# A change to a kernel

A Trainium2 kernel in raw Bass. Each change is traced through the code before it is run; then its result is given, and at the end why.

## The inputs

From the reference program:

~~~python
D_MODEL = 1024
BATCH = 1
SEQ = 256
DEPTH = 2
GRID_W = 64
CTX_LEN = 256
HEAD_DIM = 64
ATTN_WIDTH = D_MODEL // 2
N_Q_HEADS = ATTN_WIDTH // HEAD_DIM
N_KV_HEADS = N_Q_HEADS // 4
GQA_GROUP = N_Q_HEADS // N_KV_HEADS
KV_WIDTH = N_KV_HEADS * HEAD_DIM
POOL_WINDOWS = (2, 4, 8, 16)
N_POOL_GROUPS = len(POOL_WINDOWS)
POOL_WIDTH = D_MODEL // 4
POOL_GROUP = POOL_WIDTH // N_POOL_GROUPS
N_FOURIER_GROUPS = 4
FOURIER_WIDTH = D_MODEL // 4
FOURIER_GROUP = FOURIER_WIDTH // N_FOURIER_GROUPS
MIX_WIDTH = ATTN_WIDTH + POOL_WIDTH + FOURIER_WIDTH
Q_END = ATTN_WIDTH
K_END = Q_END + KV_WIDTH
KV_END = K_END + KV_WIDTH
POOL_END = KV_END + POOL_WIDTH
IN_WIDTH = POOL_END + FOURIER_WIDTH
D_FF = -(-8 * D_MODEL // (3 * 256)) * 256
Q_BLOCK = 128
ROPE_THETA = 10000.0
EPS = 1e-6
DEPTH_2 = 1
D_MIX = D_MODEL
D_ATT = D_MIX // 2
ATT_HEAD_DIM = 64
ATT_HEADS = D_ATT // ATT_HEAD_DIM
D_MLSTM = D_MIX - D_ATT
MLSTM_HEADS = 4
MLSTM_HEAD_DIM = D_MLSTM // MLSTM_HEADS
def setup_inputs(seed=0):
    out = dict(first_inputs(seed))
    for name, value in second_inputs(seed + 1).items():
        if name != "x":
            out[name + "_2"] = value
    return out
def setup_inputs(seed=0):
    import zlib
    import numpy as np
    out = dict(_drawn_inputs(seed))
    spreads = {}
    factors = {'b_ada': 2.732,
     'g_mix': 4.772,
     'g_ffn': 2.847,
     'q_gain': 8.0,
     'k_gain': 8.0,
     'pool_scale': 6.508,
     'b_ada_2': 3.596,
     'norm1_g_2': 8.0,
     'conv_b_2': 64.0,
     'attn_out_g_2': 8.0,
     'mlstm_out_g_2': 8.0,
     'norm2_g_2': 8.0,
     'b_rg_2': 8.0,
     'b_re_2': 34.337,
     'norm_f_g_2': 8.755}
    for name, (base, spread) in spreads.items():
        noise = np.random.default_rng([zlib.crc32(name.encode()), seed]).standard_normal(out[name].shape)
        drawn = base * np.exp(spread * noise) if base else spread * noise
        out[name] = jnp.asarray(drawn.astype(out[name].dtype))
    for name, factor in factors.items():
        out[name] = (out[name] * factor).astype(out[name].dtype)
    return out
~~~

## The kernel

This version passes the check below. Parts that the changes do not touch are left out, as marked.

~~~python
import numpy as np
import concourse.bass as bass
from concourse import mybir
F32 = mybir.dt.float32
F32R = mybir.dt.float32r
BF16 = mybir.dt.bfloat16
I32 = mybir.dt.int32
U32 = mybir.dt.uint32
ALU = mybir.AluOpType
ACT = mybir.ActivationFunctionType
AX = mybir.AxisListType
D = 1024
KT = 8
NEG = -1.0e30
EPS = 1e-6
HALF = 11
# ... lines 17 to 23 left out
V_N1, V_N2, V_NF, V_CW, V_CB, V_AG, V_MG = 56, 64, 72, 80, 112, 120, 124
# ... lines 25 to 27 left out
S_ID, S_BD, S_COS, S_SIN = 0, 128, 256, 512
S_END = 768
B_R2, B_TRI, B_TRIT, B_SLT, B_IOTA, B_FREQ, B_MOD, B_PICK, B_PMOD = 0, 128, 384, 512, 640, 896, 897, 1025, 1281
B_END = 1282
def constants():
# ... lines 33 to 78 left out
    res[:, S_COS:S_SIN] = np.cos(ang)
    res[:, S_SIN:S_END] = np.sin(ang)
# ... lines 81 to 86 stand in the diff
    two[:, B_IOTA:B_FREQ] = np.arange(256)
    two[:, B_PMOD] = i % CAP
# ... lines 89 to 95 left out
KB = 1024
BASE = 16512
SLOTS = 8
# ... lines 99 to 101 left out
        self.slot, self.landed, self.fill, self.used, self.after = slot, landed, fill, None, None
class Ring:
    def __init__(self, n):
        self.n, self.i, self.held, self.counts, self.inside, self.loads = n, 0, set(), [0] * n, [None] * n, []
    def plan(self, fill, hold=False, parts=1):
        while self.i % self.n in self.held:
            self.i += 1
        k = self.i % self.n
        self.i += 1
        if hold:
            self.held.add(k)
        self.counts[k] += 16 * parts
        load = Load(k, self.counts[k], fill)
        load.after, self.inside[k] = self.inside[k], load
        self.loads.append(load)
        return load
class Tile:
    def __init__(self, parts, n, N, pair=None):
        self.parts, self.n, self.N, self.out, self.pair, self.bank, self.after = parts, n, N, None, pair, None, None
def fm(ap, k):
    return ap.rearrange("p (k n) -> p k n", k=k)
def block_program(nc, A):
    def sem(name):
        return nc.alloc_semaphore(name)
    def at(name, shape, dt, off):
        return nc.alloc_sbuf_tensor_at(name, shape, dt, offset=BASE + off)
    oX, oH, oG, oR, oZ, oS, oW = 0, 16 * KB, 48 * KB, 92 * KB, 156 * KB, 176 * KB, 176 * KB + 9888
    o2 = oG + 16 * KB
    XT = at("XT", [128, KT, 512], F32, oX)
    HH = at("HH", [128, KT, 512], F32R, oH)
    HL = at("HL", [128, KT, 512], F32R, oH + 16 * KB)
    GH = at("GH", [128, HALF, 512], F32R, oG)
    GL = at("GL", [128, HALF, 512], F32R, oG + 22 * KB)
    R = [at(f"R{i}", [128, 2048], F32, oR + 8 * KB * i) for i in range(SLOTS)]
    WH = [at(f"WH{i}", [128, HALF, 128], F32R, oW + i * 11264) for i in range(2)]
    WL = [at(f"WL{i}", [128, HALF, 128], F32R, oW + i * 11264 + 5632) for i in range(2)]
    QT = at("QT", [128, 4, 512], F32, oZ)
# ... lines 139 to 141 left out
    RES = at("RES", [128, S_END], F32, oS)
    ONES = at("ONES", [128, 128], F32, oS + 3072)
    VEC = at("VEC", [128, 304], F32, oS + 3584)
# ... lines 145 to 147 left out
    ST = at("ST", [128, 48], F32, oS + 8640)
    EB = at("EB", [128, 8], F32, oS + 8832)
# ... lines 150 to 152 left out
    ZT = [at(f"ZT{i}", [128, 512], F32, oG + 2 * KB * i) for i in range(3)]
    HSQ = [at(f"HSQ{q}", [128, 512], F32, oG + 6 * KB + 2 * KB * q) for q in range(5)]
    RSQ = at("RSQ", [128, 512], F32, oG + 22 * KB)
    RSK = at("RSK", [32, 512], F32, oG + 24 * KB)
# ... lines 157 to 163 left out
    M2H = at("M2H", [128, 8, 256], F32R, oG)
    M2L = at("M2L", [128, 8, 256], F32R, oG + 8 * KB)
    QKM = at("QKM", [128, 8, 259], F32, o2)
    QK2 = at("QK2", [128, 8, 256], F32, o2 + 8320)
# ... lines 168 to 174 stand in the diff
    POSI = at("POSI", [128, 256], I32, oZ + 11 * KB)
    QA = at("QA", [128, 4, 256], F32, oZ)
# ... lines 177 to 179 left out
    OM = at("OM", [128, 4, 256], F32, oZ + 16 * KB)
    ZU = [XT[:, 0, 256:512], at("ZU1", [128, 256], F32, oG + 2 * KB)[:, :]]
# ... lines 182 to 187 stand in the diff
    QW = at("QW", [128, 4, 128], F32, oZ + 8 * KB)
    KW = at("KW", [128, 4, 128], F32, oZ + 10 * KB)
    CN = at("CN", [128, 4, 129], F32, oG + 4 * KB)
    HN = at("HN", [128, 4, 2, 128], F32, oG + 12 * KB)
    DN = at("DN", [128, 4, 256], F32, o2)
    JK = XT[:, 0, 256:512]
    AO = [XT[:, 1 + p, 256:512] for p in range(4)]
# ... lines 195 to 209 left out
    SLOT = [at(f"SLOT{i}", [128, 2, 256], F32, oH + 16 * KB + 2 * KB * i) for i in range(2)]
    SB_T = [at(f"SBT{i}", [128, 256], F32, oH + 20 * KB + KB * i) for i in range(3)]
    U = [at(f"U{i}", [128, 256], F32, oH + 23 * KB + KB * i) for i in range(2)]
# ... lines 213 to 219 stand in the diff
    OUT = at("OUT", [128, 2, 1024], F32, oR + 24 * KB)
    PS = [nc.alloc_psum_tensor(f"ps{i}", [128, 512], F32) for i in range(8)]
    ident = RES[:, S_ID:S_BD]
    bd = RES[:, S_BD:S_COS]
# ... lines 224 to 227 left out
    d_res, d_vec, d_wp, d_two, d_wr, d_out = (sem(n) for n in ("d_res", "d_vec", "d_wp", "d_two", "d_wr", "d_out"))
# ... lines 229 to 232 left out
    s_wh, s_wl, s_mm, s_xr = (sem(n) for n in ("s_wh", "s_wl", "s_mm", "s_xr"))
    s_evi, s_ztr, s_z = (sem(n) for n in ("s_evi", "s_ztr", "s_z"))
    s_hsq, s_hnm, s_hln, s_hex, s_hnd, s_rp, s_rope = (
        sem(n) for n in ("s_hsq", "s_hnm", "s_hln", "s_hex", "s_hnd", "s_rp", "s_rope"))
    s_sco, s_max, s_ex, s_rcp, s_nrm, s_tn, s_pt, s_pv = (
# ... lines 238 to 240 left out
    s_tab, s_cs, s_cv, s_cvs, s_gt, s_ao, s_m2h, s_m2l, s_mla, s_mld, s_mlp = (
        sem(n) for n in ("s_tab", "s_cs", "s_cv", "s_cvs", "s_gt", "s_ao", "s_m2h", "s_m2l", "s_mla", "s_mld", "s_mlp"))
    s_rtp, s_rta, s_rtd, s_zero, s_close, s_g2, s_rs, d_nf = (
        sem(n) for n in ("s_rtp", "s_rta", "s_rtd", "s_zero", "s_close", "s_g2", "s_rs", "d_nf"))
    s_mc, s_mn, s_num, s_hq, s_hr, s_hf, s_mt = (sem(n) for n in ("s_mc", "s_mn", "s_num", "s_hq", "s_hr", "s_hf", "s_mt"))
    s_cvt, s_warm, s_wd = sem("s_cvt"), sem("s_warm"), sem("s_wd")
    s_kq, s_hbc, s_hpk = sem("s_kq"), sem("s_hbc"), sem("s_hpk")
    s_ints, s_join, s_fsq, s_fr, s_fo = (sem(n) for n in ("s_ints", "s_join", "s_fsq", "s_fr", "s_fo"))
    ring = Ring(SLOTS)
# ... lines 250 to 269 left out
        return ring.plan(fill, parts=3)
# ... lines 271 to 282 left out
    def plan_tiles(src, cols, N, fill=0, each=8):
# ... lines 284 to 297 left out
        load = ring.plan(fill, parts=2)
        for x in range(2):
            tiles.append(Tile([(load, 128 * x, 8)], 128, N, pair=x))
        load.used = (s_wl, len(tiles))
    tok = [token_load("x"), token_load("ctx")]
    for load in tok:
        load.used = (s_xt, 8)
    plan_ada(8)
    consts, first_of = [], {}
    for i in range(2):
        N = 512 if i == 0 else 256
# ... lines 309 to 322 left out
        for load in consts[i]:
# ... lines 324 to 330 left out
        ring.held = set()
        for half in range(2):
# ... lines 333 to 344 left out
            for c in range(4):
                pair = [(down_load(A["w_down"][i], HALF * half + k0, kn, 256 * c), kn) for k0, kn in ((0, 6), (6, 5))]
                for j in range(2):
                    tiles.append(Tile([(load, 128 * j, kn) for load, kn in pair], 128, N))
# ... lines 349 to 359 stand in the diff
        if name == "g":
# ... lines 361 to 367 left out
        load.used = (s_wl, len(tiles))
# ... lines 369 to 375 stand in the diff
        for j in range(10):
            tiles[first_of["in", i] + j].out = (s_evi, 10 * i + j + 1)
    XR = {("out", 0): 0, ("down", 0, 0): 16, ("down", 0, 1): 32, ("out", 1): 48, ("down", 1, 0): 56, ("down", 1, 1): 64,
          "out2": 72}
    for key, n0 in XR.items():
# ... lines 381 to 405 left out
        tile.after = last_in.get(tile.bank)
# ... lines 407 to 409 left out
    def bank_of(t):
        return PS[tiles[t].bank]
    def rows(ap, pattern, **kw):
        return ap.rearrange(pattern, **kw)
    one, two = "(a p) -> a p", "l (a p) -> (l a) p"
# ... lines 415 to 428 left out
        for dst, src in vector_rows[odd::2]:
# ... lines 430 to 474 left out
        load, k = ada[a], a % 8
# ... lines 476 to 490 left out
        elif b in (5, 8):
# ... lines 492 to 504 left out
        which, c = b // 3, 16 * (b % 3)
        col = (V_BADA + 48 * which if which < 2 else V_BADA2) + c
        mod = MOD[:, which, c:c + 16, :].rearrange("p (g j) r -> p g j r", g=4)
        bias = VEC[:, col:col + 16].rearrange("p (g j) -> p g j", g=4).unsqueeze(3).to_broadcast([128, 4, 4, 3])
# ... lines 509 to 533 left out
    def pe_sum(e, n, k, N):
        e.wait_ge(s_sqd if k % 2 else s_sqa, 4 * n + k // 2 + 1)
        e.matmul(PS[5][:, 0:N], ONES[:, :], TMP[k % 4][:, 0:N], start=(k == 0), stop=(k == KT - 1)).then_inc(s_sum, 1)
# ... lines 537 to 546 left out
    def act_norm(e, n, N, pooled, cols, shift, dst=None):
# ... lines 548 to 564 left out
    def dve_norm(e, n, N, scale, split=True, t0=None):
# ... lines 566 to 599 left out
    IN_ROOMS = more_rooms("WI", oG + 22 * KB, oG + 30 * KB)
    GU_ROOMS = more_rooms("WG", oG + 14 * KB, oG + 36 * KB)
# ... lines 602 to 621 stand in the diff
            n_dve += 1
# ... lines 623 to 626 left out
    def views(t, k0, load, col, K, room):
# ... lines 628 to 631 left out
        if tile.pair is None:
            ncol = load_cols(load, K)
            return fm(R[load.slot][:, 0:K * ncol], K)[:, :, col:col + tile.n], room[:, k0:k0 + K, 0:tile.n]
# ... lines 635 to 640 stand in the diff
        e.wait_ge(d_ring[load.slot], load.landed)
        w, H = views(t, 0, load, col, K, room[t][0])
        e.tensor_copy(H, w).then_inc(s_wd, 1)
    def act_split(e, t):
        if t == first_third:
            e.wait_ge(*third.after.used)
        if room[t][2]:
            e.wait_ge(s_mm, room[t][2])
        k0 = 0
        for load, col, K in tiles[t].parts:
# ... lines 651 to 658 left out
        for load, col, K in tiles[t].parts:
# ... lines 660 to 671 left out
    bank_free = {}
    def pe_tile(e, t, xh, xl, ready, mid=None):
        tile, b = tiles[t], bank_of(t)
        n, N = tile.n, tile.N
# ... lines 676 to 713 left out
    def pe_linear(e, t0, n, xh, xl, ready, after=None, mid=None):
        for j in range(n):
            if t0 not in fours:
                pe_tile(e, t0 + j, xh, xl, ready if j == 0 else None)
            elif j == 0:
                pe_four(e, t0, xh, xl, ready)
            elif j >= 4:
                pe_tile(e, t0 + j, xh, xl, None, None if mid is None else lambda: mid(j))
            if after is not None:
                after(j)
    def linear(split, e, t0, n, after=None, begun=0, then=None):
        for t in range(t0 + begun, t0 + 1):
            split(e, t)
        done = max(begun, 1)
        for j in range(n):
# ... lines 729 to 741 stand in the diff
        linear(act_split, e, t0, n, after, begun, then)
    def dve_linear(e, t0, n, after=None, begun=0, then=None):
# ... lines 744 to 748 left out
    def dve_residual(e, t, key, i, j, gate, streams):
        e.wait_ge(s_mm, t + 1)
        for s in range(streams):
            sl = slice(256 * s, 256 * s + 256)
# ... lines 753 to 755 left out
    def late(j, add):
        if j:
            add(j - 1)
        if j == KT - 1:
            add(j)
# ... lines 761 to 763 left out
    def act_in(e, i, j):
        t = first_of["in", i] + j
        N = tiles[t].N
        e.wait_ge(s_mm, t + 1)
        if j == 0:
            dst = KTr[:, 0:N]
        elif j in ROW_OF:
# ... lines 771 to 773 left out
            dst = ZT[z % 3][:, 0:N]
        else:
            dst = QT[:, j - 2, 0:N]
# ... lines 777 to 797 left out
        src, n = head_job(i, q)
# ... lines 799 to 809 left out
        root, sums = (RSQ[:, 0:n], PS[4][:, 0:n]) if queries else (RSK[:, :], PS[5][0:32, :])
        c = 4 * i + 2 * queries
        e.wait_ge(s_hnm, 2 * i + 1 + queries)
        e.activation(root, sums, ACT.Ln, bias=EB[0:128 if queries else 32, 0:1], scale=1.0 / 64).then_inc(s_kq, 1)
        e.wait_ge(s_kq, c + 1)
        e.activation(root, root, ACT.Exp, scale=-0.5).then_inc(s_kq, 1)
# ... lines 816 to 839 left out
        src, n = head_job(i, q)
# ... lines 841 to 855 left out
    def dve_rope(e, r, dst, straight, turned, cos, sin, a):
        e.tensor_tensor(a[:, 0:256], turned, sin, ALU.mult).then_inc(s_rope, 1)
        e.tensor_tensor(dst, straight, cos, ALU.mult).then_inc(s_rope, 1)
        e.wait_ge(s_rope, 3 * r + 2)
        e.tensor_tensor(dst, dst, a[:, 0:256], ALU.add).then_inc(s_rope, 1)
# ... lines 861 to 1012 left out
        A, s = steps[x - 2]
# ... lines 1014 to 1089 left out
    def dve_divide2(e, s):
# ... lines 1091 to 1095 left out
        for g in range(2):
            v = 48 + 2 * s + g
            e.wait_ge(s_rcp, v + 1)
# ... lines 1099 to 1106 stand in the diff
            for j in range(a + 1):
                last = e.transpose(PS[6][:, 256 * g + 128 * j:256 * g + 128 * j + 128], P2[v % 4][:, 128 * j:128 * j + 128], ident)
            last.then_inc(s_tn, 1)
    def act_turned2(e, s):
# ... lines 1111 to 1114 left out
        for g in range(2):
            e.activation(PT2[g][:, 0:a + 1, 128 * a:128 * a + 128], PS[6][:, 256 * g:256 * g + n].rearrange("p (j n) -> p j n", n=128),
# ... lines 1117 to 1123 stand in the diff
            for j in range(n):
                for g in range(2):
# ... lines 1126 to 1130 left out
    def act_out2(e, m):
        e.wait_ge(s_pv, 24 + 2 * m + 2)
        e.activation(AO[m], PS[7][:, 0:256], ACT.Copy).then_inc(s_ao, 1)
    def pool_squares_a(e):
        for m in range(4):
            e.wait_ge(s_ao, m + 1)
            e.tensor_tensor(SQ[m // 2][:, 256 * (m % 2):256 * (m % 2) + 256], AO[m], AO[m], ALU.mult).then_inc(s_hsq, 1)
    def pe_sums_a(e):
# ... lines 1139 to 1158 stand in the diff
            e.wait_ge(s_gl, o - 2)
        if scale is None:
            e.tensor_copy(t[:, 0:256], bank[:, 0:256]).then_inc(s_ot, 1)
        else:
            e.tensor_scalar(t[:, 0:256], bank[:, 0:256], scale, None, ALU.mult).then_inc(s_ot, 1)
# ... lines 1164 to 1166 left out
    def dve_out(e, o, bank, m, lo, scale=None):
# ... lines 1168 to 1192 left out
        for o, (S, x) in enumerate(MIX[i]):
# ... lines 1194 to 1223 left out
        for o, (S, x) in enumerate(MIX[i]):
# ... lines 1225 to 1235 left out
        for o, (S, x) in enumerate(MIX[i]):
# ... lines 1237 to 1247 left out
        N, g = tiles[t].N, 11 * (2 * i + half) + m
# ... lines 1249 to 1261 left out
        N, g = tiles[t].N, 11 * (2 * i + half) + m
# ... lines 1263 to 1286 left out
        N = 512 if i == 0 else 256
# ... lines 1288 to 1291 left out
        def sums(n, key):
            def after(j):
                fills = GAP.get(n, ()) if j == KT - 1 else ()
                for a in fills[0:2]:
                    pe_fill(e, a)
                late(j, lambda k: pe_sum(e, n, k, N))
                for a in fills[2:]:
                    pe_fill(e, a)
            return after
# ... lines 1301 to 1310 left out
        N, ns = (512, 2) if i == 0 else (256, 1)
        t0 = first_of["in", i]
# ... lines 1313 to 1322 left out
        def sums(n, key):
            def add(k):
                if k % 2 == 0:
                    x_done(e, key, k, ns)
                act_square(e, n, k, N)
            return add
# ... lines 1329 to 1344 left out
    def dve_layer(e, i):
        N, ns = (512, 2) if i == 0 else (256, 1)
        t0 = first_of["in", i]
# ... lines 1348 to 1354 left out
        def residual(key, gate, n=None):
# ... lines 1356 to 1359 left out
            def after(j):
# ... lines 1361 to 1384 left out
    def pool_second(e):
# ... lines 1386 to 1400 stand in the diff
        e.wait_ge(s_tab, 2)
# ... lines 1402 to 1408 left out
        for q, (c, src) in enumerate(((c1, ang), (c2, rr), (c3, rr))):
# ... lines 1410 to 1427 left out
    def act_copy2(e, j):
# ... lines 1429 to 1431 left out
        e.wait_ge(s_mm, t + 1)
        src = bank_of(t)[:, 0:256]
        if name == "qa":
            e.activation(QA[:, m, :], src, ACT.Copy, scale=0.125).then_inc(s_evi, 1)
        elif name == "ka":
            e.activation(KA[:, m, :], src, ACT.Copy).then_inc(s_evi, 1)
# ... lines 1438 to 1445 stand in the diff
            n, c = conv_of[j]
            e.activation(QKM[:, c, 3:259], src, ACT.Copy).then_inc(s_cv, 1)
            e.activation(QK2[:, c, :], src, ACT.Identity, bias=VEC[:, V_CB + c:V_CB + c + 1],
                         scale=VEC[:, V_CW + 24 + c:V_CW + 24 + c + 1]).then_inc(s_cv, 1)
# ... lines 1450 to 1459 left out
    def act_silu2(e, h):
        e.wait_ge(s_cvt, 6 * h + 6)
        for c in (h, 4 + h):
            e.activation(QK2[:, c, :], QK2[:, c, :], ACT.Silu).then_inc(s_cvs, 1)
# ... lines 1464 to 1476 stand in the diff
        e.wait_ge(s_ztr, 10 + q + 1)
# ... lines 1478 to 1496 stand in the diff
        e.wait_ge(s_cs, 2)
# ... lines 1498 to 1504 stand in the diff
            pe_gate_columns(e)
# ... lines 1506 to 1510 left out
        if 0 <= j - 11 < 8:
# ... lines 1512 to 1523 stand in the diff
            pe_state(e, STAGE2.index(j))
        if j in STAGE3:
            pe_heads(e, STAGE3.index(j))
    def act_in2_end(e, j):
# ... lines 1528 to 1530 left out
        if 0 <= j - 11 < 8:
# ... lines 1532 to 1545 stand in the diff
            act_silu2(e, 0)
# ... lines 1547 to 1558 stand in the diff
    def dve_in2_end(e, j):
        if j == 5:
# ... lines 1561 to 1602 stand in the diff
        e.wait_ge(*done)
        e.activation(M2H[:, m, :], src, ACT.Copy).then_inc(s_m2h, 1)
    def dve_mixed2(e, m, src):
        e.wait_ge(s_m2h, m + 1)
        e.tensor_tensor(M2L[:, m, :], src, M2H[:, m, :].bitcast(F32), ALU.subtract).then_inc(s_m2l, 1)
    ab, cum, mm_ = (XT[0:4, 5 + j, 256:512] for j in range(3))
    lf, bb, em, nm, wi = ab, GI[:, :], GF[:, :], ab, cum
    def act_gates(e):
        e.wait_ge(s_gt, 2)
        e.activation(ab, GF[:, :], ACT.Abs).then_inc(s_mla, 1)
        e.wait_ge(s_mla, 1)
        e.activation(ab, ab, ACT.Exp, scale=-1.0).then_inc(s_mla, 1)
        e.wait_ge(s_mla, 2)
        e.activation(ab, ab, ACT.Ln, bias=ONES[0:4, 0:1]).then_inc(s_mla, 1)
    def act_gate_exps(e):
        e.wait_ge(s_mld, 9)
# ... lines 1619 to 1629 stand in the diff
    def act_head_squares(e, h):
        e.wait_ge(s_num, 5 * h + 5)
        if h:
            e.wait_ge(s_hq, 2 * h)
# ... lines 1634 to 1644 stand in the diff
        e.wait_ge(s_mla, 3)
        e.scalar_tensor_tensor(lf, GF[:, :], 0.0, ab, ALU.min, ALU.subtract).then_inc(s_mld, 1)
        e.wait_ge(s_mld, 1)
        for c in range(2):
            sl = slice(128 * c, 128 * c + 128)
            e.tensor_tensor_scan(cum[:, sl], ones4, lf[:, sl], 0.0, ALU.mult, ALU.add).then_inc(s_mld, 1)
    def dve_gate_scan(e):
        e.wait_ge(s_mld, 3)
        e.tensor_tensor(bb, GI[:, :], cum, ALU.subtract).then_inc(s_mld, 1)
        e.wait_ge(s_mld, 4)
        e.tensor_tensor_scan(mm_[:, 0:128], bb[:, 0:128], bb[:, 0:128], 0.0, ALU.max, ALU.max).then_inc(s_mld, 1)
        e.wait_ge(s_mld, 5)
        e.tensor_tensor(S1[:, :], cum[:, 127:128], mm_[:, 127:128], ALU.add).then_inc(s_mld, 1)
    def dve_gate_rest(e):
        e.wait_ge(s_mld, 6)
        e.tensor_tensor_scan(mm_[:, 128:256], bb[:, 128:256], bb[:, 128:256], S1[:, 0:1], ALU.max, ALU.max).then_inc(s_mld, 1)
        e.wait_ge(s_mld, 7)
        e.tensor_scalar(nm, mm_, -1.0, None, ALU.mult).then_inc(s_mld, 1)
        e.tensor_tensor(em, cum, mm_, ALU.add).then_inc(s_mld, 1)
    def dve_gate_columns(e):
# ... lines 1665 to 1679 stand in the diff
    def dve_heads(e, h):
        d, bound = ST[:, 2 * h:2 * h + 2], BC[:, 8:16].rearrange("p (c h) -> p c h", c=2)[:, :, h]
        e.wait_ge(s_mn, h + 1)
        e.tensor_tensor(d, PS[5][:, 256:258], bound, ALU.max).then_inc(s_num, 1)
        e.wait_ge(s_num, 5 * h + 1)
        e.scalar_tensor_tensor(d, PS[5][:, 256:258], -1.0, d, ALU.mult, ALU.max).then_inc(s_num, 1)
        e.wait_ge(s_num, 5 * h + 2)
        e.reciprocal(d, d).then_inc(s_num, 1)
        e.wait_ge(s_num, 5 * h + 3)
        for c in range(2):
# ... lines 1690 to 1707 stand in the diff
        last.then_inc(s_mlp, 1)
    def pe_decay(e):
        e.wait_ge(s_mld, 8)
# ... lines 1711 to 1721 left out
    def pe_weighted(e, h):
        e.wait_ge(*((s_mld, 12 + 3 * h) if h else (s_ao, 4)))
        e.wait_ge(s_cvs, 2 * h + 2)
        for c in range(2):
            sl = slice(128 * c, 128 * c + 128)
            last = e.matmul(PS[7][:, sl], QK2[:, 4 + h, sl], QK2[:, h, sl], start=True, stop=True)
        last.then_inc(s_mlp, 1)
# ... lines 1729 to 1743 stand in the diff
            if c:
                e.matmul(PS[5][:, sl], QW[:, h, :], CN[:, h, 0:128], start=False, stop=True)
        for c in range(2):
            sl = slice(128 * c, 128 * c + 128)
# ... lines 1748 to 1751 left out
    def pe_head_turn(e, h):
        e.wait_ge(s_hf, 2 * h + 2)
        for c in range(2):
            last = e.transpose(PS[TURN_BANK[h]][:, 128 * c:128 * c + 128], HN[:, h, c, :], ident)
        last.then_inc(s_mt, 1)
    def mixed2(k):
        return (s_m2l, k + 1)
# ... lines 1759 to 1780 stand in the diff
            if k % 2 == 0:
                x_done(e, "out2", k, 1)
# ... lines 1783 to 1786 left out
    def dve_second(e):
        dve_norm(e, 4, 256, one_scale(4, 8, V_N1), t0=first_of["in2"])
# ... lines 1789 to 1803 stand in the diff
        def add(k):
# ... lines 1805 to 1807 left out
        def after(j):
# ... lines 1809 to 1811 left out
        dve_norm(e, 5, 256, one_scale(5, 32, V_N2), split=False)
# ... lines 1813 to 1840 left out
    LOADS = 6
    def expert_view(b, j):
        src = w_src[(0, 1, 0, 1, 2, 2)[j]]
# ... lines 1844 to 1848 left out
        src, kn = expert_view(b, j)
        load = ring.plan(lambda e, k: e.dma_start(fm(R[k][:, :], kn), src).then_inc(d_ring[k], 16))
        load.used = (X0.used, LOADS * b + j + 1)
# ... lines 1852 to 2055 left out
        S, g = SLOT[B % 2], X.base // BATCH + B
# ... lines 2057 to 2083 left out
        slot, count, value = X.rooms[LOADS * b + j]
# ... lines 2085 to 2352 left out
~~~

## The check

Each version is built for the chip and then run in the instruction-level simulator with its race detector on. The run must end, and the outputs must be finite and agree with the reference within bounds. A version can fail by a data race, a semaphore race, a deadlock, NaN or inf, wrong values, a read of memory that it has not written, or a refusal by the build. The simulator fills memory that was never written with NaN and refuses most reads of bytes that still belong to an earlier tile.

## Change 1, to the kernel above

~~~diff
--- before.py
+++ after.py
@@ -81,6 +81,7 @@
     two = np.zeros((128, B_END))
     i = np.arange(128)
     two[:, B_R2:B_TRI] = r2.T
+    two[:, B_TRI:B_TRI + 128] = i[:, None] % 32 == 16 * (i[None, :] // 64)
     two[:, B_TRI + 128:B_TRIT] = np.where(i[None, :] <= i[:, None], 0, NEG)
     two[:, B_TRIT:B_SLT] = np.where(i[:, None] <= i[None, :], 0, NEG)
     two[:, B_SLT:B_IOTA] = i[:, None] < i[None, :]
@@ -168,7 +169,6 @@
     TWO = at("TWO", [128, B_END], F32, o2 + 16512)
     GI = at("GI", [4, 256], F32, o2 + 23712)
     GF = at("GF", [4, 256], F32, o2 + 24736)
-    BG = at("BG", [4, 2], F32, o2 + 25760)
     SEL = at("SEL", [4, 4, 128], F32, o2 + 25792)
     BC = at("BC", [128, 16], F32, o2 + 27840)
     S1 = at("S1", [4, 1], F32, o2 + 27904)
@@ -182,6 +182,7 @@
     RT2 = [at(f"RTA{j}", [128, 256], F32, oG + KB * j) for j in range(2)]
     P2 = [at(f"PB{j}", [128, 256], F32, oG + (4 + j) * KB) for j in range(4)]
     PT2 = [at(f"PTB{j}", [128, 2, 256], F32, oG + (8 + 2 * j) * KB) for j in range(2)]
+    RSA = at("RSA", [128, 256], F32, oG + 7 * KB)
     SQ = [at(f"SQ{j}", [128, 512], F32, oG + (12 + 2 * j) * KB) for j in range(2)]
     WT = at("WT", [128, 4, 256], F32, oZ)
     SWt = at("SWt", [128, 4, 256], F32, oZ + 4 * KB)
@@ -213,7 +214,7 @@
     SIL = at("SIL", [128, 4, 32], F32, oH + 25 * KB)
     HT = [at(f"HT{i}", [128, 4, 32], F32, oH + 26 * KB + 512 * i) for i in range(2)]
     Y = [at(f"Y{i}", [128, 256], F32, oH + 27 * KB + KB * i) for i in range(2)]
-    ZERO = at("ZERO", [128, 512], BF16, oH + 30 * KB)
+    ZERO = at("ZERO", [128, 512], BF16, o2 + 12 * KB)
     SS = at("SS", [128, 2, 4], F32, oH + 29 * KB)
     RS = at("RS", [128, 2], F32, oH + 29 * KB + 64)
     JUNK = [at(f"JUNK{i}", [128, 256], F32, oH + 16 * KB + KB * i) for i in range(8)]
@@ -349,11 +350,9 @@
                     for load, _ in pair:
                         load.used = (s_wl, len(tiles))
     first_of["in2"] = len(tiles)
-    pieces = [("qa", m) for m in range(4)] + [("ka", m) for m in range(4)] + [("va", m) for m in range(4)] + [("g", 0)]
-    for h in range(4):
-        pieces += [(n, h) for n in ("q", "v", "k")]
-    pieces += [("o", h) for h in range(4)]
-    third = ring.plan(None, hold=True, parts=0)
+    pieces = [("qa", m) for m in range(4)] + [("g", 0)] + [(n, m) for n in ("ka", "va", "v") for m in range(4)]
+    pieces += [(n, h) for h in range(4) for n in ("q", "k")] + [("o", h) for h in range(4)]
+    third, fourth = (ring.plan(None, hold=True, parts=0) for _ in range(2))
     column_of = {"qa": 0, "ka": 512, "va": 1024, "q": 1536, "k": 2048, "v": 2560, "o": 3072}
     halves = {}
     for j, (name, m) in enumerate(pieces):
@@ -369,7 +368,8 @@
     N_IN2 = len(pieces)
     first_of["out2"] = len(tiles)
     plan_tiles(A["w_out_2"][0], [128 * m for m in range(8)], 256)
-    third.used = (s_mm, first_of["out2"] + 3)
+    third.used = (s_mm, first_of["out2"])
+    fourth.used = (s_mm, first_of["out2"] + 3)
     ring.held = set()
     N_TILES = len(tiles)
     for i in range(2):
@@ -602,20 +602,25 @@
     IN2_ROOMS = more_rooms("WJ", oG + 8 * KB, oG + 16 * KB)
     fours = {first_of["in", 0]: IN_ROOMS, first_of["in", 1]: IN_ROOMS, first_of["gu", 0, 0]: GU_ROOMS,
              first_of["gu", 1, 0]: GU_ROOMS, first_of["in2"]: IN2_ROOMS}
-    W3 = (at("W3H", [128, 8, 128], F32R, oR + 8 * KB * third.slot), at("W3L", [128, 8, 128], F32R, oR + 8 * KB * third.slot + 4 * KB))
-    fours[first_of["out2"]] = [None, (at("WOH", [128, 8, 128], F32R, oH), at("WOL", [128, 8, 128], F32R, oH + 4 * KB))]
-    in_turn = [(WH[0], WL[0]), (WH[1], WL[1]), W3]
+    def held(tag, load):
+        return [at(f"{tag}{x}", [128, 8, 128], F32R, oR + 8 * KB * load.slot + 4 * KB * y) for y, x in enumerate("HL")]
+    OUT2_ROOMS = [held("WQ", fourth)] + [[at(f"WO{j}{x}", [128, 8, 128], F32R, oH + 8 * KB * j + 4 * KB * y)
+                                          for y, x in enumerate("HL")] for j in range(4)]
+    in_turn = [(WH[0], WL[0]), (WH[1], WL[1]), held("WP", third)]
     room, x, users = {}, 0, [0, 0, 0]
-    first_third = first_of["in2"] + 4
+    first_third, t2 = first_of["in2"] + 5, first_of["out2"]
+    fours[t2] = OUT2_ROOMS
     for t in range(N_TILES):
         t0 = t - 2 if t - 2 in fours else t - 3 if t - 3 in fours else None
-        if t0 is not None and fours[t0][t - t0 - 2] is not None:
+        if t2 + 2 <= t < t2 + 7:
+            room[t] = (*OUT2_ROOMS[t - t2 - 2], t2 if t > t2 + 2 else 0)
+        elif t0 is not None:
             room[t] = (*fours[t0][t - t0 - 2], t0)
-            continue
-        x = 2 if t == first_third else x % (3 if first_third < t < first_of["out2"] + 3 else 2)
-        room[t] = (*in_turn[x], users[x])
-        users[x] = t + 1
-        x += 1
+        else:
+            x = 2 if t == first_third else x % (3 if first_third < t < t2 else 2)
+            room[t] = (*in_turn[x], users[x])
+            users[x] = t + 1
+            x += 1
     high, n_act, n_dve = {}, 0, 0
     for t in range(N_TILES):
         if t - 2 in fours or t - 3 in fours:
@@ -635,6 +640,8 @@
         return (R[load.slot][:, :].rearrange("p (k h n) -> p k h n", k=8, h=2)[:, :, :, 64 * tile.pair:64 * tile.pair + 64],
                 room[:, 0:8, :].rearrange("p k (h n) -> p k h n", h=2))
     def dve_high(e, t):
+        if t == t2 + 2:
+            e.wait_ge(*fourth.after.used)
         if room[t][2]:
             e.wait_ge(s_mm, room[t][2])
         load, col, K = tiles[t].parts[0]
@@ -729,13 +736,15 @@
             ahead = j + 1 if t0 not in fours else j + 4 if j < 2 else j + 1
             if t0 == first_of["in2"]:
                 ahead = j + 4 if j < 3 else j + 2
+            elif t0 == t2:
+                ahead = j + 4
             while done < min(ahead + 1, n):
                 split(e, t0 + done)
                 done += 1
             if j == n - 1 and then is not None:
                 split(e, then)
             if j >= n - 2 and t0 == first_of["in2"]:
-                split(e, first_of["out2"] + j - n + 2)
+                split(e, t2 + j - n + 2)
             if after is not None:
                 after(j)
     def act_linear(e, t0, n, after=None, begun=0, then=None):
@@ -1099,8 +1108,7 @@
             e.tensor_scalar(P2[v % 4][:, 0:n], P2[v % 4][:, 0:n], stats(v)[:, 2:3], None, ALU.mult).then_inc(s_nrm, 1)
     def pe_turn2(e, s):
         a = s % 2
-        if s:
-            e.wait_ge(s_pt, 48 + 2 * s)
+        e.wait_ge(*((s_pt, 48 + 2 * s) if s else (s_rope, 54)))
         for g in range(2):
             v = 48 + 2 * s + g
             e.wait_ge(s_nrm, v + 1)
@@ -1117,7 +1125,7 @@
                          ACT.Copy).then_inc(s_pt, 1)
     def pe_values2(e, m):
         e.wait_ge(s_pt, 48 + 4 * m + 4)
-        e.wait_ge(s_z, 14)
+        e.wait_ge(s_z, 10 + m + 1)
         if m:
             e.wait_ge(s_ao, m)
         for lo, hi, n in ((0, 128, 1), (128, 256, 2)):
@@ -1139,20 +1147,21 @@
         e.wait_ge(s_mld, 12)
         for m in range(4):
             e.wait_ge(s_hsq, 10 + m + 1)
-            c = slice(256 * (m % 2), 256 * (m % 2) + 256)
-            e.matmul(PS[4 + m // 2][:, c], bd, SQ[m // 2][:, c], start=True, stop=True).then_inc(s_hnm, 1)
-    def act_roots_a(e):
-        for x in range(2):
-            e.wait_ge(s_hnm, 4 + 2 * x + 2)
-            e.activation(SQ[x][:, :], PS[4 + x][:, :], ACT.Ln, bias=EB[:, 0:1], scale=1.0 / 64).then_inc(s_hln, 1)
-        for x in range(2):
-            e.wait_ge(s_hln, x + 1)
-            e.activation(SQ[x][:, :], SQ[x][:, :], ACT.Exp, scale=-0.5).then_inc(s_hex, 1)
+            last = e.matmul(PS[4][32 * m:32 * m + 32, 0:256], bd[:, 0:128:4], SQ[m // 2][:, 256 * (m % 2):256 * (m % 2) + 256],
+                            start=True, stop=True)
+        last.then_inc(s_hnm, 1)
+    SPREAD_BANK = (4, 7, 6, 5)
+    def pe_spread_a(e):
+        e.wait_ge(s_hex, 1)
+        e.wait_ge(s_mld, 24)
+        e.wait_ge(s_num, 15)
+        for m in range(4):
+            r = slice(32 * m, 32 * m + 32)
+            e.matmul(PS[SPREAD_BANK[m]][:, 0:256], TWO[r, B_TRI:B_TRI + 128], RSA[r, :], start=True, stop=True).then_inc(s_hbc, 1)
     def dve_norms_a(e):
         for m in range(4):
-            e.wait_ge(s_hex, m // 2 + 1)
-            e.scalar_tensor_tensor(AO[m], AO[m], VEC[:, V_AG + m:V_AG + m + 1], SQ[m // 2][:, 256 * (m % 2):256 * (m % 2) + 256],
-                                   ALU.mult, ALU.mult).then_inc(s_hnd, 1)
+            e.wait_ge(s_hbc, 7 + m)
+            e.scalar_tensor_tensor(AO[m], AO[m], VEC[:, V_AG + m:V_AG + m + 1], PS[SPREAD_BANK[m]][:, 0:256], ALU.mult, ALU.mult)                .then_inc(s_hnd, 1)
     def dve_out_copy(e, o, bank, scale=None):
         t = MU[o % 3]
         if o >= 3:
@@ -1386,15 +1395,15 @@
         e.wait_ge(s_mx, 30)
         e.dma_start(POSI[:, :], A["positions_2"][0].partition_broadcast(128)).then_inc(d_two, 16)
         e.dma_start(EB[:, 2:4], A["k_two"][:, B_FREQ:B_FREQ + 2]).then_inc(d_two, 16)
+        for j in range(2):
+            e.dma_start(EB[0:4, 4 + j:5 + j], A["b_gate_2"][0][4 * j:4 * j + 4].rearrange("(h o) -> h o", o=1)).then_inc(d_two, 16)
         e.wait_ge(s_mm, first_of["in2"])
         e.dma_start(TWO[:, :], A["k_two"]).then_inc(d_two, 16)
-        for j in range(2):
-            e.dma_start(BG[:, j:j + 1], A["b_gate_2"][0][4 * j:4 * j + 4].rearrange("(h o) -> h o", o=1)).then_inc(d_two, 16)
     LIM = 3.1415925
     ang, nn, rr, rc, mk = (TMP[j][:, 256:512] for j in range(5))
     cos2, sin2 = cos1, sin1
     def dve_angles(e):
-        e.wait_ge(d_two, 32)
+        e.wait_ge(d_two, 64)
         e.tensor_copy(ang, POSI[:, :]).then_inc(s_tab, 1)
         e.wait_ge(s_tab, 1)
         e.tensor_scalar(ang, ang, EB[:, 2:3], None, ALU.mult).then_inc(s_tab, 1)
@@ -1438,8 +1447,8 @@
         elif name in ("va", "v"):
             q = ROWS2[j]
             if q >= 2:
-                e.wait_ge(s_ztr, 10 + (q - 1 if q < 4 else q))
-            e.activation(ZU[q % 2 if q < 4 else 0], src, ACT.Copy).then_inc(s_evi, 1)
+                e.wait_ge(s_ztr, 10 + q - 1)
+            e.activation(ZU[q % 2], src, ACT.Copy).then_inc(s_evi, 1)
         elif name == "o":
             e.activation(OM[:, m, :], src, ACT.Copy).then_inc(s_evi, 1)
         else:
@@ -1464,13 +1473,9 @@
     def pe_rows2(e, j):
         q = ROWS2[j]
         e.wait_ge(*tiles[first_of["in2"] + j].out)
-        e.wait_ge(*((s_z, 10 + q) if q else (s_rope, 54)))
-        if q == 5:
-            e.wait_ge(s_mld, 10)
-        elif q == 7:
-            e.wait_ge(s_mla, 14)
+        e.wait_ge(*((s_z, 10 + q) if q else (s_rope, 48)))
         for a in range(2):
-            last = e.transpose(PS[3][:, 128 * a:128 * a + 128], ZU[q % 2 if q < 4 else 0][:, 128 * a:128 * a + 128], ident)
+            last = e.transpose(PS[3][:, 128 * a:128 * a + 128], ZU[q % 2][:, 128 * a:128 * a + 128], ident)
         last.then_inc(s_ztr, 1)
     def dve_rows2(e, j):
         q = ROWS2[j]
@@ -1478,19 +1483,19 @@
         e.tensor_copy((VA if q < 4 else VM)[:, :, 128 * (q % 4):128 * (q % 4) + 128],
                       PS[3][:, 0:256].rearrange("p (a n) -> p a n", n=128)).then_inc(s_z, 1)
     def dve_gates(e):
-        t = first_of["in2"] + 12
+        t = first_of["in2"] + 4
         e.wait_ge(s_mm, t + 1)
         for x, dst in enumerate((GI, GF)):
-            e.tensor_scalar(dst[:, :], bank_of(t)[32 * x:32 * x + 4, 0:256], BG[:, x:x + 1], None, ALU.add).then_inc(s_gt, 1)
+            e.tensor_scalar(dst[:, :], bank_of(t)[32 * x:32 * x + 4, 0:256], EB[0:4, 4 + x:5 + x], None, ALU.add).then_inc(s_gt, 1)
     def pe_rotary2(e, m):
         e.wait_ge(s_evi, 20 + 4 + m + 1)
         e.wait_ge(d_two, 80)
-        if m:
-            e.wait_ge(s_rope, 30 + 6 * m)
+        if m >= 2:
+            e.wait_ge(s_rope, 30 + 6 * (m - 1))
         else:
             e.wait_ge(*tiles[first_of["in2"] + 3].out)
         for x, src in enumerate((QA, KA)):
-            last = e.matmul(PS[3][:, 256 * x:256 * x + 256], TWO[:, B_R2:B_R2 + 128], src[:, m, :], start=True, stop=True)
+            last = e.matmul(PS[3 + 3 * (m % 2)][:, 256 * x:256 * x + 256], TWO[:, B_R2:B_R2 + 128], src[:, m, :], start=True, stop=True)
         last.then_inc(s_rp, 1)
     def dve_rotary2(e, m):
         e.wait_ge(s_rp, 6 + m + 1)
@@ -1498,7 +1503,8 @@
         for x, src in enumerate((QA, KA)):
             if m:
                 e.wait_ge(s_rope, 30 + 3 * (2 * m + x - 1))
-            dve_rope(e, 10 + 2 * m + x, src[:, m, :], src[:, m, :], PS[3][:, 256 * x:256 * x + 256], cos2, sin2, RT2[x])
+            dve_rope(e, 10 + 2 * m + x, src[:, m, :], src[:, m, :], PS[3 + 3 * (m % 2)][:, 256 * x:256 * x + 256], cos2, sin2,
+                     RT2[x])
     STAGE1, STAGE2, STAGE3 = (22, 23, 24, 26), (23, 24, 25, 27), (24, 25, 26, 28)
     def pe_in2_end(e, j):
         if j == 18:
@@ -1512,12 +1518,14 @@
             pe_turn2(e, j - 11)
         if j in (13, 15, 17, 19):
             pe_values2(e, (j - 13) // 2)
-        if 5 <= j < 9:
-            pe_rotary2(e, j - 5)
+        if 6 <= j < 10:
+            pe_rotary2(e, j - 6)
         if j - 1 in ROWS2:
             pe_rows2(e, j - 1)
-        if j == 21:
+        if j == 22:
             pe_sums_a(e)
+        elif j == 27:
+            pe_spread_a(e)
         if j in STAGE1:
             pe_weighted(e, STAGE1.index(j))
         if j in STAGE2:
@@ -1532,14 +1540,12 @@
             act_turned2(e, j - 11)
         if j in (14, 16, 18, 20):
             act_out2(e, (j - 14) // 2)
-        if j == 13:
+        if j == 5:
             act_gates(e)
-        elif j == 17:
+        elif j == 9:
             act_gate_exps(e)
         elif j == 19:
             act_decay(e)
-        elif j == 22:
-            act_roots_a(e)
         if j in STAGE2:
             act_state(e, STAGE2.index(j))
         if j == 21:
@@ -1547,12 +1553,12 @@
             act_silu2(e, 1)
         elif j == 23:
             act_silu2(e, 2)
+        elif j == 25:
+            act_silu2(e, 3)
+            act_head_squares(e, 0)
         elif j == 26:
-            act_silu2(e, 3)
-        if j in (25, 26, 27):
-            act_head_squares(e, j - 25)
-        if j == 27:
-            act_head_roots(e, 0, 3)
+            act_head_squares(e, 1)
+            act_roots(e)
         elif j == 28:
             e.wait_ge(s_evi, 40)
             e.activation(OM[:, :, :], OM[:, :, :], ACT.Sigmoid).then_inc(s_mla, 1)
@@ -1561,42 +1567,42 @@
             e.memset(QKM[:, :, 0:3], 0.0).then_inc(s_tab, 1)
             for h in range(4):
                 e.tensor_scalar(SEL[:, h, :], ONES[0:4, :], ident[0:4, h:h + 1], None, ALU.mult).then_inc(s_tab, 1)
-        if 6 <= j < 10:
-            dve_rotary2(e, j - 6)
+        if 7 <= j < 11:
+            dve_rotary2(e, j - 7)
         if j == 18:
             dve_gate_columns(e)
         if j - 1 in ROWS2:
             dve_rows2(e, j - 1)
         if j in conv_of:
             dve_taps(e, j)
-        elif j == 12:
+        elif j == 4:
             dve_gates(e)
         if 0 <= j - 9 < 8:
             dve_max2(e, j - 9)
         if 0 <= j - 10 < 8:
             dve_divide2(e, j - 10)
-        if j == 14:
+        if j == 6:
             dve_gate_sums(e)
-        elif j == 15:
+        elif j == 7:
             dve_gate_scan(e)
-        elif j == 16:
+        elif j == 8:
             dve_gate_rest(e)
         elif j == 18:
             dve_decay(e)
-        elif j == 24:
+        elif j == 27:
+            dve_high(e, t2 + 2)
             dve_norms_a(e)
-        elif j == 25:
             for m in range(4):
                 e.wait_ge(s_hnd, 10 + m + 1)
                 e.tensor_copy(M2H[:, m, :], AO[m]).then_inc(s_m2h, 1)
-        elif j == 26:
             for m in range(4):
                 dve_mixed2(e, m, AO[m])
+        elif j == 28:
+            dve_high(e, t2 + 3)
+            dve_head_scale(e, 0)
+            dve_head_scale(e, 1)
         if j in STAGE1:
             dve_weighted(e, STAGE1.index(j))
-        if j == 28:
-            for h in range(3):
-                dve_head_scale(e, h)
         if j in STAGE3:
             dve_heads(e, STAGE3.index(j))
     def act_mixed2(e, m, src, done):
@@ -1619,11 +1625,9 @@
         e.activation(em, em, ACT.Exp, scale=-1.0).then_inc(s_mla, 1)
         e.activation(wi[:, 0:128], mm_[:, 128:256], ACT.Exp, bias=S1[:, 0:1], scale=-1.0).then_inc(s_mla, 1)
     def act_decay(e):
-        for h in range(4):
-            e.wait_ge(s_mld, 11 + h // 2)
-            for c in range(2):
-                sl = slice(128 * c, 128 * c + 128)
-                e.activation(WT[:, h, sl], WT[:, h, sl], ACT.Exp, bias=BC[:, 4 * c + h:4 * c + h + 1]).then_inc(s_mla, 1)
+        for x in range(2):
+            e.wait_ge(s_mld, 11 + x)
+            e.activation(WT[:, 2 * x:2 * x + 2, :], WT[:, 2 * x:2 * x + 2, :], ACT.Exp).then_inc(s_mla, 1)
     def act_state(e, h):
         e.wait_ge(s_mc, h + 1)
         e.activation(CN[:, h, :], PS[3][:, 256:385], ACT.Copy).then_inc(s_mla, 1)
@@ -1634,11 +1638,20 @@
         for c in range(2):
             e.activation(JK[:, 128 * c:128 * c + 128], HN[:, h, c, :], ACT.Square, accum_out=ST[:, 8 + 2 * h + c:9 + 2 * h + c])\
                 .then_inc(s_hq, 1)
-    def act_head_roots(e, h0, h1):
-        ss, n0 = ST[:, 8 + 2 * h0:8 + 2 * h1], 2 if h0 else 0
-        e.wait_ge(s_hq, 2 * h1)
+    def act_roots(e):
+        e.wait_ge(s_hnm, 5)
+        e.activation(RSA[:, :], PS[4][:, 0:256], ACT.Ln, bias=EB[:, 0:1], scale=1.0 / 64).then_inc(s_hln, 1)
+        act_head_log(e, 0)
+        e.wait_ge(s_hln, 1)
+        e.activation(RSA[:, :], RSA[:, :], ACT.Exp, scale=-0.5).then_inc(s_hex, 1)
+        act_head_exp(e, 0)
+    def act_head_log(e, h):
+        ss = ST[:, 8 + 2 * h:12 + 2 * h]
+        e.wait_ge(s_hq, 2 * h + 4)
         e.activation(ss, ss, ACT.Ln, bias=EB[:, 0:1], scale=1.0 / 128).then_inc(s_hr, 1)
-        e.wait_ge(s_hr, n0 + 1)
+    def act_head_exp(e, h):
+        ss = ST[:, 8 + 2 * h:12 + 2 * h]
+        e.wait_ge(s_hr, h + 1)
         e.activation(ss, ss, ACT.Exp, scale=-0.5).then_inc(s_hr, 1)
     def dve_gate_sums(e):
         ones4 = ONES[0:4, 0:128]
@@ -1665,15 +1678,19 @@
         e.wait_ge(s_mlp, 1)
         e.tensor_copy(BC[:, :], PS[3][:, 0:16]).then_inc(s_mld, 1)
     def dve_decay(e):
+        e.wait_ge(s_mld, 10)
         for x in range(2):
             e.wait_ge(s_mlp, 2 + x)
-            e.tensor_tensor(WT[:, 2 * x:2 * x + 2, :].rearrange("p h (c n) -> p (h c) n", c=2),
-                            PS[4 + x][:, :].rearrange("p (b n) -> p b n", n=128),
-                            TWO[:, B_TRIT:B_TRIT + 128].unsqueeze(1).to_broadcast([128, 4, 128]), ALU.add).then_inc(s_mld, 1)
+            for h in (2 * x, 2 * x + 1):
+                for c in range(2):
+                    sl, p = slice(128 * c, 128 * c + 128), 256 * (h % 2) + 128 * c
+                    last = e.scalar_tensor_tensor(WT[:, h, sl], PS[4 + x][:, p:p + 128], BC[:, 4 * c + h:4 * c + h + 1],
+                                                  TWO[:, B_TRIT:B_TRIT + 128], ALU.add, ALU.add)
+            last.then_inc(s_mld, 1)
     K_SCALE = float(128 ** -0.5)
     def dve_weighted(e, h):
         e.wait_ge(s_mlp, 6 + 2 * h)
-        e.wait_ge(s_mla, 7 + 2 * h)
+        e.wait_ge(s_mla, 6 + h // 2)
         e.tensor_tensor(QW[:, h, :], QK2[:, h, 128:256], PS[6][:, 128 * h:128 * h + 128], ALU.mult).then_inc(s_mld, 1)
         e.tensor_scalar(KW[:, h, :], PS[7][:, 256:384], WT[:, h, 127:128], K_SCALE, ALU.mult, ALU.mult).then_inc(s_mld, 1)
         e.scalar_tensor_tensor(SWt[:, h, :], PS[7][:, 0:256], K_SCALE, WT[:, h, :], ALU.mult, ALU.mult).then_inc(s_mld, 1)
@@ -1690,18 +1707,18 @@
             e.tensor_scalar(HN[:, h, c, :], PS[5][:, 128 * c:128 * c + 128], ST[:, 2 * h + c:2 * h + c + 1], None, ALU.mult)\
                 .then_inc(s_num, 1)
     def dve_head_scale(e, h):
-        e.wait_ge(s_hr, 2 if h < 3 else 4)
+        e.wait_ge(s_hr, 2 + 2 * (h // 2))
         for c in range(2):
             e.tensor_scalar(HN[:, h, c, :], HN[:, h, c, :], ST[:, 8 + 2 * h + c:9 + 2 * h + c], None, ALU.mult).then_inc(s_hf, 1)
-    TURN_BANK = (4, 6, 7, 5)
+    TURN_BANK = (6, 4, 7, 5)
     def dve_gated(e, h):
         e.wait_ge(s_mt, h + 1)
-        e.wait_ge(s_mla, 18)
+        e.wait_ge(s_mla, 12)
         e.scalar_tensor_tensor(DN[:, h, :], PS[TURN_BANK[h]][:, 0:256], VEC[:, V_MG + h:V_MG + h + 1], OM[:, h, :], ALU.mult,
                                ALU.mult).then_inc(s_mld, 1)
     def pe_gate_columns(e):
         e.wait_ge(s_mla, 5)
-        e.wait_ge(s_z, 15)
+        e.wait_ge(s_z, 18)
         for x, src in enumerate((bb, em)):
             for c in range(2):
                 last = e.transpose(PS[3][:, 8 * x + 4 * c:8 * x + 4 * c + 4], src[:, 128 * c:128 * c + 128], ident[0:4, 0:4])
@@ -1729,15 +1746,17 @@
         e.transpose(PS[7][:, 256:384], QK2[:, 4 + h, 0:128], ident).then_inc(s_mlp, 1)
     def pe_state(e, h):
         e.wait_ge(s_mld, 14 + 3 * h)
-        e.wait_ge(s_z, 17 if h == 0 else 18)
         if h:
-            e.wait_ge(s_mla, 13 + h)
+            e.wait_ge(s_mla, 7 + h)
         e.matmul(PS[3][:, 256:384], KW[:, h, :], VM[:, 0, 128 * h:128 * h + 128], start=True, stop=True)
         e.matmul(PS[3][:, 384:385], KW[:, h, :], ONES[:, 0:1], start=True, stop=True).then_inc(s_mc, 1)
     def pe_heads(e, h):
         e.wait_ge(s_mld, 15 + 3 * h)
-        e.wait_ge(s_mla, 14 + h)
-        e.wait_ge(*((s_num, 5 * h) if h else (s_hln, 2)))
+        e.wait_ge(s_mla, 8 + h)
+        if h:
+            e.wait_ge(s_num, 5 * h)
+        if h == 3:
+            e.wait_ge(s_hnd, 14)
         for c in range(2):
             sl = slice(128 * c, 128 * c + 128)
             e.matmul(PS[5][:, sl], SWt[:, h, sl], VM[:, c, 128 * h:128 * h + 128], start=True, stop=(c == 0))
@@ -1759,22 +1778,24 @@
     def pe_second(e):
         pe_linear(e, first_of["in2"], N_IN2, hh, hl, waiting(e, normed(4)), lambda j: pe_in2_end(e, j))
         def ready(k):
-            if k == 1:
-                for h in range(3):
-                    pe_head_turn(e, h)
-            elif k == 5:
-                pe_head_turn(e, 3)
+            for h in {1: (0, 1), 5: (2, 3)}.get(k, ()):
+                pe_head_turn(e, h)
             e.wait_ge(*mixed2(k))
-        bank_free[first_of["out2"] + 3] = (s_mla, 17)
-        pe_linear(e, first_of["out2"], 8, lambda k, N: M2H[:, k, :], lambda k, N: M2L[:, k, :], ready,
-                  lambda j: late(j, lambda k: pe_sum(e, 5, k, 256)))
+        def sums(j):
+            if j >= 4:
+                pe_sum(e, 5, 2 * j - 8, 256)
+                pe_sum(e, 5, 2 * j - 7, 256)
+        bank_free[t2 + 3] = (s_mla, 11)
+        pe_linear(e, t2, 8, lambda k, N: M2H[:, k, :], lambda k, N: M2L[:, k, :], ready, sums)
     def act_second(e):
         act_split(e, first_of["in2"] + 1)
         act_rstd(e, 4, 256, 4)
         act_norm(e, 4, 256, False, 256, lambda k: MOD[:, 2, k, V2:V2 + 1])
         act_linear(e, first_of["in2"], N_IN2, lambda j: act_in2_end(e, j), begun=4)
+        act_head_squares(e, 2)
         act_head_squares(e, 3)
-        act_head_roots(e, 3, 4)
+        act_head_log(e, 2)
+        act_head_exp(e, 2)
         for h in range(4):
             act_mixed2(e, 4 + h, DN[:, h, :], (s_mld, 25 + h))
         def add(k):
@@ -1789,15 +1810,15 @@
         for t in range(first_of["in2"] + 1, first_of["in2"] + 4):
             dve_split(e, t)
         dve_linear(e, first_of["in2"], N_IN2, lambda j: dve_in2_end(e, j), begun=4)
-        t2 = first_of["out2"]
-        dve_high(e, t2 + 2)
-        dve_high(e, t2 + 3)
-        for h in range(3):
-            dve_gated(e, h)
+        dve_gated(e, 0)
+        dve_gated(e, 1)
+        dve_mixed2(e, 4, DN[:, 0, :])
+        dve_mixed2(e, 5, DN[:, 1, :])
+        dve_head_scale(e, 2)
         dve_head_scale(e, 3)
-        for h in range(3):
-            dve_mixed2(e, 4 + h, DN[:, h, :])
+        dve_gated(e, 2)
         dve_gated(e, 3)
+        dve_mixed2(e, 6, DN[:, 2, :])
         dve_mixed2(e, 7, DN[:, 3, :])
         dve_split(e, t2 + 2)
         dve_split(e, t2 + 3)
~~~

### Trace

1. Hunks in order.
   - Constants: `two[:, B_TRI:B_TRI + 128]`, formerly zeros, gets a 0/1 matrix.
   - `BG` goes. Its values move to `EB[0:4, 4:6]`.
   - `RSA` appears at oG+7K. `ZERO` moves to o2+12K.
   - Pieces are reordered, and `fourth` is a second held ring slot. Out2 gets five rooms.
   - `pe_turn2`, `pe_values2`, `pe_rows2` and `pe_rotary2` change waits. Rotary alternates banks 3 and 6.
   - The norm of the attention output becomes packed sums in bank 4, roots in RSA and a spread into banks 4, 7, 6, 5.
   - Gates run earlier. `s_mla` counts shrink, and decay takes its bias on DVE. Turn banks, head roots, the tail order and the norm-5 sums change.

2. Piece indices are qa 0-3, g 4, ka 5-8, va 9-12, v 13-16, (q,k) 17-24 and o 25-28, so 29 in all. Copies that raise `s_evi` number 4+4+8+8 = 24 if q/k count, but q/k raise `s_cv`. Corrected, it is 4+4+8+4 = 20, so the base of 20 reaches 40, which `e.wait_ge(s_evi, 40)` wants.

3. Is d_two consistent? POSI, EB and the two gate columns give 64, matching `e.wait_ge(d_two, 64)`. TWO makes 80, matching `pe_rotary2`. DVE passed 64 before `dve_gates`, so the EB bias is written. Other users of EB columns 4 and 5 are not printed.

4. Rotary: m=0 uses bank 3, m=1 bank 6, m=2 bank 3 after `s_rope` 36, and m=3 bank 6 after 42. The first row transpose reuses bank 3 after 48, which is the end of m=2. `pe_turn2(0)` reuses bank 6 after 54, the end of m=3. Every reuse has its reader behind it. PE issues rotary at j=6..9 and DVE consumes at 7..10, so there is no cycle. The first use of bank 6 follows hidden readers of layer 1.

5. Rows: copy q at j=9+q writes `ZU[q % 2]` and needs `s_ztr` 10+q-1, the transpose of q-2, issued at PE j=8+q. For q=7 it is 16, reached at j=15. `pe_values2(m)` needs `s_z` 11+m, exactly its own VA piece. `s_z` 18 for gate columns comes from DVE j=17, before PE j=18 needs it.

6. Gates at j=4 read `bank_of(t)` of tile 4. GI and GF lie in the old GL area, and PE has finished all down tiles by then. ACT at j=5 waits `s_gt` 2. DVE raises `s_mld` to 3, 6 and 9 at j=6, 7 and 8, and ACT j=9 waits 9. Do the XT[0:4,5..7,256:512] temporaries collide with cos2/sin2, still read until j=10? RES has S_COS and S_SIN areas of 256 each, the likely home, but the alias line is left out.

7. `s_mla`: gates 3, exps 5, decay 7, states 8..11, sigmoid 12. `pe_state` waits 7+h, `pe_heads` 8+h, `bank_free` 11 and `dve_gated` 12. All agree. `dve_weighted` waits 6+h//2, the half of WT it reads. Decay adds BC column 4c+h, the former bias, then exponentiates, so the values are equal. Each scalar_tensor_tensor has one PSUM tensor and one SBUF tensor, which is legal. Only the last of four increments, and the PSUM page describes VectorE's queue as strict FIFO.

8. Packed sums: `bd[:, 0:128:4]` yields 32 columns, column c belonging to head c//16. Quadrant m of bank 4 therefore holds head sums in rows 32m..32m+15 and 32m+16..32m+31. The spread matrix picks row%32 = 0 for n<64 and 16 otherwise, which is correct. Can the four K=32 matmuls collide? The Trainium skill's page "PSUM — Partial Sum Buffer" warns that different row tiles may not write one bank together. `SPREAD_BANK = (4, 7, 6, 5)` gives each its own. The sums share bank 4 but lie in different column quadrants, which the same page permits, and their `first_mm` clears stay per quadrant.

9. Spread reuse: bank 4 was read by Ln before `s_hex` 1. Banks 6 and 7 were read by `dve_weighted(3)`, `s_mld` 24. Bank 5 was read by `dve_heads(2)`, `s_num` 15. `pe_heads(3)` returns to bank 5 after `s_hnd` 14. `s_hnm` goes 4 to 5. `s_hbc` has an assumed base of 6, set in hidden lines.

10. Cycle check at j=26..28. ACT 26 needs `s_hnm` 5 from PE 22 and `s_hq` 4 from squares 0 and 1, whose `s_num` values come at DVE 24 and 25. PE 27 needs DVE 26 and ACT 26. DVE 27 needs PE 27. PE 28 needs `s_hnd` from DVE 27. DVE 28 `dve_high(t2+3)` needs `s_mm` t2, raised before `pe_heads(3)`. No loop forms.

11. Overlaps: RSA is P2[3], last read by PE at j=18, and later M2H[7], written after gated 3. HN covers SQ. PE reads SQ at j=22, before `dve_heads(0)` can see `s_mn`. M2H 0-3 cover RT2 and ZU1, both finished by j=17. M2L 4 and 5 cover HN 0 and 1, whose turns are awaited through `s_mt`.

12. Tail: ready(1) turns heads 0 and 1 after `s_hf` 4. DVE gates them, then mixes 4 and 5, then scales 2 and 3 on `s_hr` 4. ACT raises that from `act_head_log(2)` and `act_head_exp(2)` before its mixes. ready(5) turns 2 and 3 after DVE passed mixed 5. `s_hr` runs 1, 2, 3, 4 and fits.

13. Rooms: t2+2 sits in slot `fourth`, guarded by `fourth.after.used`. t2+3..t2+6 sit at oH..oH+32K, each waiting `s_mm` t2, after the last read of HH and HL. t2+7 returns to WH/WL. `fourth.used` is t2+3, the end of its tile. Sums at j=4..7 cover k=0..7.

14. ZERO at o2+12K lies in QK2. Its memset and wait are left out. The old home lay in HL, live through in2, so a wait on in2's end would also cover QK2, whose last readers precede PE tile 28.

15. Does anything read the formerly zero `TWO[:, B_TRI:B_TRI + 128]`? The 256-wide block of zeros plus a triangle looks like an additive mask for the second query block. If `dve_max2` adds all 256 columns, one row in sixteen gets +1 on half its early keys, a wrong softmax. Those lines are left out, and only the diagonal half may be used.

16. Weighing: every printed count, bank and overlap closes. The riskiest new access is the spread into bank 5, closed by `e.wait_ge(s_num, 15)` and `e.wait_ge(s_hnd, 14)`. Remaining doubts are the hidden mask read (wrong values), then ZERO's writer. A pass is the forecast, with wrong values as the chief alternative.

Verdict before the run: it passes the check (chance of passing: 66 in 100).

### Result

The version passed the check. It also gave the right result on a Trainium2 chip.

## Why change 1 passed

A near version failed with a data race:

~~~text
RaceCondition: Single-core race (core 0)
WRITE(WO3L_209) without proper synchronization with prior op WRITE(ZERO_176) which is Pool instruction #60, but this WRITE is only synchronized with Pool instructions through #55.
Prior Instruction I-15979 :  PL Memset out=[dt.bfloat16@ZERO_176_set:[[512, 128], [1, 512]]] mode=Const constant=0  update:S[s_zero]++1
Current Instruction I-2144 : DVE TensorTensor wait:S[s_wh]>=180 out=[dt.float32r@WO3L_209_set:[[1024, 128], [1, 1024]]] in=[dt.float32@R0_54_set:[[2048, 128], [256, 8], [1, 128]], dt.float32@WO3H_208_set:[[1024, 128], [1, 1024]]] op=AluOpType.subtract  update:S[s_wl]++1
~~~

From that version to this one:

~~~diff
--- before.py
+++ after.py
@@ -215,5 +215,5 @@
     HT = [at(f"HT{i}", [128, 4, 32], F32, oH + 26 * KB + 512 * i) for i in range(2)]
     Y = [at(f"Y{i}", [128, 256], F32, oH + 27 * KB + KB * i) for i in range(2)]
-    ZERO = at("ZERO", [128, 512], BF16, oH + 30 * KB)
+    ZERO = at("ZERO", [128, 512], BF16, o2 + 12 * KB)
     SS = at("SS", [128, 2, 4], F32, oH + 29 * KB)
     RS = at("RS", [128, 2], F32, oH + 29 * KB + 64)
~~~

The place that could break most easily is the first writing of the new out2 rooms. `WO{j}{x}` stands at `oH + 8 * KB * j + 4 * KB * y`, so WO3L fills oH+28K to oH+32K. `ZERO`, [128, 512] in BF16, takes 1 KiB per partition. At its old place, oH+30K, it lies inside WO3L.

The near version's message names exactly that pair. The Pool memset of `ZERO_176` is instruction #60, while the DVE subtract into `WO3L_209` is ordered only behind Pool work through #55. The versions differ in the one line that now reads `ZERO = at("ZERO", [128, 512], BF16, o2 + 12 * KB)`.

The deciding rule comes from the message: two writes to the same bytes need an order between them. The new place lies inside QK2 (o2+8320 to o2+16512), away from every WO room. QK2's last readers, in `pe_weighted` and `dve_weighted` for head 3, come before the end of in2. The memset's own wait is left out, so its order behind them rests on the pass.

In the kernel before the change ZERO also stood at oH+30K. There, of the out2 rooms, only `WOH` and `WOL` used this region, at oH to oH+8K, so nothing of out2 reached it.

The trace in hindsight. The forecast was right. Steps 13 and 14 touch the deciding place. Step 13 lists rooms over oH to oH+32K, and step 14 looks at ZERO's new home. Neither says that the old home, oH+30K, would lie inside WO3L, which is why the move matters. Step 2's first count is wrong: 4+4+8+8 leaves out the four o copies, and with q and k counted the total would be 28; the corrected 20 is right. Step 14 rested on the left-out memset and its wait, step 15 on the left-out mask reads, step 6 on a guessed alias of cos2 and sin2, and step 9 on an assumed `s_hbc` base of 6. The passing result settles these doubts for the simulator; the chip's right result is reported separately. The mask fault that step 15 raised as possible shows no effect in this version.

To carry over. When new weight rooms are laid over a region once used by something dead, list every small buffer in the same byte range, including those first written by another engine for a later phase, and check that each such write is ordered with the rooms or moved out of them.
